# RG-LRU tail of the fused block rescheduled: block squares summed on VectorE before a shorter ones-matmul, with related steps of ScalarE, VectorE and TensorE moved

A Trainium2 kernel in raw Bass, reviewed for correctness before it was run.

## The reference

~~~python
import jax, jax.numpy as jnp
from jax import lax
import numpy as np
D_MODEL = 1024
BATCH = 1
SEQ = 512
DEPTH = 1
ATTN_HEADS = 8
HEAD_DIM = 64
ATTN_WIDTH = ATTN_HEADS * HEAD_DIM
ROT_DIM = HEAD_DIM // 4
ROPE_THETA = 500000.0
DILATED_PATTERNS = ((128, 1), (512, 4), (2048, 16))
Q_BLOCK = 128
LRU_WIDTH = D_MODEL - ATTN_WIDTH
LRU_BLOCKS = 8
LRU_BLOCK = LRU_WIDTH // LRU_BLOCKS
CONV_WIDTH = 4
LRU_C = 8.0
IN_WIDTH = 3 * ATTN_WIDTH + 2 * LRU_WIDTH
D_FF = 4 * D_MODEL
EPS = 1e-6
kernel_name = "hymba_style_rglru_dilated_attn_block"
def rms_norm(x, g):
    xf = x.astype(jnp.float32)
    y = xf * lax.rsqrt(jnp.mean(xf * xf, axis=-1, keepdims=True) + EPS)
    return (y * g.astype(jnp.float32)).astype(x.dtype)
def partial_rope(x, cos, sin):
    half = ROT_DIM // 2
    xf = x.astype(jnp.float32)
    x1 = xf[..., :half]
    x2 = xf[..., half:ROT_DIM]
    c = cos[None, :, None, :]
    s = sin[None, :, None, :]
    out = jnp.concatenate([x1 * c - x2 * s, x2 * c + x1 * s, xf[..., ROT_DIM:]], axis=-1)
    return out.astype(x.dtype)
def dilated_attention(q, k, v):
    B, S, H, Dh = q.shape
    scale = HEAD_DIM ** -0.5
    n_blocks = S // Q_BLOCK
    def one_block(start):
        qb = lax.dynamic_slice_in_dim(q, start, Q_BLOCK, axis=1)
        t = start + jnp.arange(Q_BLOCK)
        outs, lses = [], []
        for w, d in DILATED_PATTERNS:
            offs = jnp.arange(w // d + 1) * d
            idx = t[:, None] - offs[None, :]
            valid = idx >= 0
            idx = jnp.maximum(idx, 0)
            kg = jnp.take(k, idx, axis=1)
            vg = jnp.take(v, idx, axis=1)
            s = jnp.einsum('bqhd,bqnhd->bhqn', qb, kg,
                           preferred_element_type=jnp.float32) * scale
            s = jnp.where(valid[None, None], s, -jnp.inf)
            lse = jax.nn.logsumexp(s, axis=-1)
            p = jnp.exp(s - lse[..., None])
            o = jnp.einsum('bhqn,bqnhd->bqhd', p, vg.astype(jnp.float32))
            outs.append(o)
            lses.append(lse)
        alpha = jax.nn.softmax(jnp.stack(lses, axis=0), axis=0)
        alpha = jnp.transpose(alpha, (0, 1, 3, 2))[..., None]
        out = jnp.sum(alpha * jnp.stack(outs, axis=0), axis=0)
        return out.astype(q.dtype)
    starts = jnp.arange(n_blocks) * Q_BLOCK
    blocks = lax.map(one_block, starts)
    return jnp.transpose(blocks, (1, 0, 2, 3, 4)).reshape(B, S, H, Dh)
def _lin_comb(left, right):
    a1, b1 = left
    a2, b2 = right
    return a1 * a2, a2 * b1 + b2
def rg_lru_branch(xb, gate_in, conv_w, conv_b, w_r, b_r, w_i, b_i, lam):
    B, S, _ = xb.shape
    xp = jnp.pad(xb, ((0, 0), (CONV_WIDTH - 1, 0), (0, 0)))
    xc = conv_b + sum(xp[:, j:j + S] * conv_w[j] for j in range(CONV_WIDTH))
    xf = xc.astype(jnp.float32)
    xblk = xf.reshape(B, S, LRU_BLOCKS, LRU_BLOCK)
    r = jax.nn.sigmoid(jnp.einsum('bsnc,ncd->bsnd', xblk, w_r.astype(jnp.float32))
                       + b_r.astype(jnp.float32)).reshape(B, S, LRU_WIDTH)
    i = jax.nn.sigmoid(jnp.einsum('bsnc,ncd->bsnd', xblk, w_i.astype(jnp.float32))
                       + b_i.astype(jnp.float32)).reshape(B, S, LRU_WIDTH)
    log_a = -LRU_C * r * jax.nn.softplus(-lam.astype(jnp.float32))
    a = jnp.exp(log_a)
    bx = jnp.sqrt(-jnp.expm1(2.0 * log_a)) * (i * xf)
    _, h = lax.associative_scan(_lin_comb, (a, bx), axis=1)
    y = jax.nn.gelu(gate_in.astype(jnp.float32)) * h
    return y.astype(xb.dtype)
def setup_inputs(seed: int = 0) -> dict:
    key = jax.random.key(seed)
    ks = jax.random.split(key, 20)
    f32 = jnp.float32
    nrm = lambda k, shape, scale: jax.random.normal(k, shape, f32) * scale
    gain = lambda k, shape: 1.0 + 0.02 * jax.random.normal(k, shape, f32)
    x = jax.random.normal(ks[0], (BATCH, SEQ, D_MODEL), f32)
    u = jax.random.uniform(ks[9], (DEPTH, LRU_WIDTH), f32, 0.9, 0.999)
    a0 = u ** (1.0 / LRU_C)
    lru_lambda = jnp.log(a0) - jnp.log1p(-a0)
    return {
        "x": x,
        "norm1_g": gain(ks[1], (DEPTH, D_MODEL)),
        "w_in": nrm(ks[2], (DEPTH, D_MODEL, IN_WIDTH), D_MODEL ** -0.5),
        "conv_w": nrm(ks[3], (DEPTH, CONV_WIDTH, LRU_WIDTH), CONV_WIDTH ** -0.5),
        "conv_b": nrm(ks[4], (DEPTH, LRU_WIDTH), 0.02),
        "w_rgate": nrm(ks[5], (DEPTH, LRU_BLOCKS, LRU_BLOCK, LRU_BLOCK), LRU_BLOCK ** -0.5),
        "b_rgate": nrm(ks[6], (DEPTH, LRU_BLOCKS, LRU_BLOCK), 0.02),
        "w_igate": nrm(ks[7], (DEPTH, LRU_BLOCKS, LRU_BLOCK, LRU_BLOCK), LRU_BLOCK ** -0.5),
        "b_igate": nrm(ks[8], (DEPTH, LRU_BLOCKS, LRU_BLOCK), 0.02),
        "lru_lambda": lru_lambda,
        "attn_out_g": gain(ks[10], (DEPTH, ATTN_WIDTH)),
        "lru_out_g": gain(ks[11], (DEPTH, LRU_WIDTH)),
        "w_out": nrm(ks[12], (DEPTH, D_MODEL, D_MODEL), D_MODEL ** -0.5),
        "norm2_g": gain(ks[13], (DEPTH, D_MODEL)),
        "w_mlp_up": nrm(ks[14], (DEPTH, D_MODEL, D_FF), D_MODEL ** -0.5),
        "w_mlp_down": nrm(ks[15], (DEPTH, D_FF, D_MODEL), D_FF ** -0.5),
        "final_g": gain(ks[16], (D_MODEL,)),
    }
def reference(x, norm1_g, w_in, conv_w, conv_b, w_rgate, b_rgate, w_igate, b_igate,
              lru_lambda, attn_out_g, lru_out_g, w_out, norm2_g, w_mlp_up, w_mlp_down,
              final_g):
    B, S, _ = x.shape
    pos = jnp.arange(S, dtype=jnp.float32)
    inv_freq = ROPE_THETA ** (-jnp.arange(0, ROT_DIM, 2, dtype=jnp.float32) / ROT_DIM)
    ang = pos[:, None] * inv_freq[None, :]
    cos, sin = jnp.cos(ang), jnp.sin(ang)
    splits = [ATTN_WIDTH, 2 * ATTN_WIDTH, 3 * ATTN_WIDTH, 3 * ATTN_WIDTH + LRU_WIDTH]
    h = x
    for l in range(DEPTH):
        u = rms_norm(h, norm1_g[l])
        z = u @ w_in[l]
        q, k, v, xl, gl = jnp.split(z, splits, axis=-1)
        q = partial_rope(q.reshape(B, S, ATTN_HEADS, HEAD_DIM), cos, sin)
        k = partial_rope(k.reshape(B, S, ATTN_HEADS, HEAD_DIM), cos, sin)
        v = v.reshape(B, S, ATTN_HEADS, HEAD_DIM)
        attn = dilated_attention(q, k, v).reshape(B, S, ATTN_WIDTH)
        lru = rg_lru_branch(xl, gl, conv_w[l], conv_b[l], w_rgate[l], b_rgate[l],
                            w_igate[l], b_igate[l], lru_lambda[l])
        mixed = jnp.concatenate([rms_norm(attn, attn_out_g[l]),
                                 rms_norm(lru, lru_out_g[l])], axis=-1)
        h = h + mixed @ w_out[l]
        u = rms_norm(h, norm2_g[l])
        f = jnp.square(jax.nn.relu(u @ w_mlp_up[l]))
        h = h + f @ w_mlp_down[l]
    return rms_norm(h, final_g)
_drawn_inputs = setup_inputs
def setup_inputs(seed=0):
    import zlib
    import numpy as np
    out = dict(_drawn_inputs(seed))
    spreads = {}
    factors = {'b_rgate': 8.0,
     'b_igate': 8.0,
     'attn_out_g': 5.121,
     'lru_out_g': 5.056,
     'norm2_g': 3.597,
     'final_g': 2.856}
    for name, (base, spread) in spreads.items():
        noise = np.random.default_rng([zlib.crc32(name.encode()), seed]).standard_normal(out[name].shape)
        drawn = base * np.exp(spread * noise) if base else spread * noise
        out[name] = __import__('jax').numpy.asarray(drawn.astype(out[name].dtype))
    for name, factor in factors.items():
        out[name] = (out[name] * factor).astype(out[name].dtype)
    return out
~~~

## The kernel before

This version passed the check below.

Parts that the change does not touch are left out, as marked.

~~~python
import concourse.bass as bass
from concourse import mybir
from contextlib import ExitStack
SEQ, D_MODEL, D_FF = 512, 1024, 4096
HEADS, HEAD_DIM, ROT = 8, 64, 16
WIDTH = HEADS * HEAD_DIM
CONV_WIDTH = 4
EPS = 1e-6
P = 128
COLS = 512
TILES = SEQ // P
KB = D_MODEL // P
CB = WIDTH // P
UNIT_KB = 2
PANEL_UNITS = KB // UNIT_KB
RAW = 4
RING = 6
MLP_RING = 8
GROUP_FF = 1024
GROUPS = D_FF // GROUP_FF
PARAM_ROWS = CONV_WIDTH * CB + 5 * CB
MASKED = -1e30
IN_PANELS = [("q", 0), ("xl", 3), ("gl", 4), ("k", 1), ("v", 2)]
IN_UNITS = PANEL_UNITS * len(IN_PANELS)
IN_STEPS = TILES * len(IN_PANELS)
OUT_UNITS = 2 * PANEL_UNITS
MIX_UNITS = IN_UNITS + OUT_UNITS
GROUP_UNITS = 4 * PANEL_UNITS
GROUP_STEPS = 8
ITEMS = HEADS * TILES
BANKS = 4
def layer_kernel(nc, x, norm1_g, w_in, conv_w, conv_b, w_rgate, b_rgate, w_igate, b_igate, lru_lambda,
# ... lines 33 to 35 left out
    ALU, ACT, AX = mybir.AluOpType, mybir.ActivationFunctionType, mybir.AxisListType
# ... lines 37 to 41 left out
    with ctx:
        def sb(name, shape, dt=f32, stack=ctx):
            return stack.enter_context(nc.sbuf_tensor(name, shape, dt))
        def sem(name):
            return ctx.enter_context(nc.semaphore(name))
# ... lines 47 to 54 left out
        ident = sb("ident", [P, P])
        ones = sb("ones", [P, 1])
        minus_half = sb("minus_half", [P, TILES])
        bias8 = sb("bias8", [P, SEQ])
# ... lines 59 to 68 left out
        rstd = sb("rstd", [P, 5, TILES])
        lru_sq = sb("lru_sq", [P, TILES])
        neg_max = sb("neg_max", [P, ITEMS])
        denom = sb("denom", [P, ITEMS])
# ... lines 73 to 78 left out
        gelu_g = sb("gelu_g", [P, CB, SEQ], stack=first)
        conv_in = sb("conv_in", [P, CB, SEQ + CONV_WIDTH - 1], stack=first)
        first.close()
        lru_hi = sb("lru_hi", [P, CB, SEQ], f32r, stack=mixer)
# ... lines 83 to 105 left out
        ps = [ctx.enter_context(nc.psum_tensor(f"ps{2 * n}{2 * n + 1}", [P, 2 * COLS], f32)) for n in range(4)]
        def bank(b, cols=COLS):
            return ps[b // 2][:, (b % 2) * COLS:(b % 2) * COLS + cols]
        x_in = [sem(f"x_in{t}") for t in range(TILES)]
        raw_in = [sem(f"raw_in{s}") for s in range(RAW)]
        gain1_in, gain2_in, final_gain_in = sem("gain1_in"), sem("gain2_in"), sem("final_gain_in")
        tables_in, param_in, gate_w_in = sem("tables_in"), sem("param_in"), sem("gate_w_in")
        out_stored = [sem(f"out_stored{b}") for b in range(2)]
        pool_step, consts_ready, gate_w_clear = sem("pool_step"), sem("consts_ready"), sem("gate_w_clear")
        hi_done, lo_done, unit_used = sem("hi_done"), sem("lo_done"), sem("unit_used")
        step_done, in_evac, out_evac = sem("step_done"), sem("in_evac"), sem("out_evac")
        sq_done, rstd_ready = sem("sq_done"), sem("rstd_ready")
        row_normed, rows_turned = sem("row_normed"), sem("rows_turned")
        u_hi_done, u_ready = sem("u_hi_done"), sem("u_ready")
        dve_step, params_turned, params_ready, decay_ready = sem("dve_step"), sem("params_turned"), sem("params_ready"), sem("decay_ready")
        exp_lam = sem("exp_lam")
        roped, qk_turned, qk_evac = sem("roped"), sem("qk_turned"), sem("qk_evac")
        conv_done, gates_done, sig_done = sem("conv_done"), sem("gates_done"), sem("sig_done")
        a_done, tanh_done, a_sq_done, ix_done = sem("a_done"), sem("tanh_done"), sem("a_sq_done"), sem("ix_done")
        root_arg, root_done, y_done = sem("root_arg"), sem("root_done"), sem("y_done")
        y_sq_done, lru_hi_done, lru_ready = sem("y_sq_done"), sem("lru_hi_done"), sem("lru_ready")
        lru_sum_done, lru_sum_read, lru_rstd = sem("lru_sum_done"), sem("lru_sum_read"), sem("lru_rstd")
        scores_done, max_done, exp_done = sem("scores_done"), sem("max_done"), sem("exp_done")
        prob_turned, even_evac, odd_evac, pv_done = sem("prob_turned"), sem("even_evac"), sem("odd_evac"), sem("pv_done")
        att_out, att_sq, att_gained, att_turned = sem("att_out"), sem("att_sq"), sem("att_gained"), sem("att_turned")
        att_hi_done, att_ready, att_rstd = sem("att_hi_done"), sem("att_ready"), sem("att_rstd")
        sq2_done, rstd2_ready, row2_normed, rows2_turned = sem("sq2_done"), sem("rstd2_ready"), sem("row2_normed"), sem("rows2_turned")
        u2_hi_done, u2_ready = sem("u2_hi_done"), sem("u2_ready")
        up_done, up_free, down_done, down_free = sem("up_done"), sem("up_free"), sem("down_done"), sem("down_free")
        relu_done, squared, f_hi_done, f_ready = sem("relu_done"), sem("squared"), sem("f_hi_done"), sem("f_ready")
        mlp_unit_used = sem("mlp_unit_used")
        sq3_done, rstd3_ready, final_normed = sem("sq3_done"), sem("rstd3_ready"), sem("final_normed")
        def slot_of(n):
            if n < MIX_UNITS:
                return n % RING
            m = (n - MIX_UNITS) % MLP_RING
            return RING + m if m < 2 else (MIX_UNITS + m - MLP_RING) % RING
        def wait_unit_released(eng, n):
            if n < IN_UNITS:
                panel, q = divmod(n, PANEL_UNITS)
                if q == PANEL_UNITS - 1:
# ... lines 147 to 235 left out
        def _(pool):
# ... lines 237 to 242 left out
            then(pool.affine_select(out=ident[:, :], in_=ident[:, :], compare_op=ALU.not_equal, fill=1.0, base=0,
                                    pattern=[[-1, P]], channel_multiplier=1))
            then(pool.memset(ones[:, :], 1.0))
            then(pool.memset(minus_half[:, :], -0.5))
            then(pool.memset(prob_t[:, :, :], 0.0))
            pool.memset(conv_in[:, :, 0:CONV_WIDTH - 1], 0.0).then_inc(consts_ready, 1)
            def inverse_rms(kind, t, n, total, done):
                width = D_MODEL if kind in (N1, N2, FIN) else WIDTH
                then(pool.tensor_scalar(mean_sq[:, kind, t:t + n], total, 1.0 / width, EPS, ALU.mult, ALU.add))
                pool.tensor_tensor(rstd[:, kind, t:t + n], mean_sq[:, kind, t:t + n], minus_half[:, 0:n], ALU.pow)\
                    .then_inc(done, 1)
            def add_halves(kind, t):
                then(pool.tensor_tensor(sum_sq[:, kind, t:t + 1], sum_sq[:, kind, t:t + 1],
                                        sum_sq[:, kind, TILES + t:TILES + t + 1], ALU.add))
            def rope_tile(r):
                t = r % TILES
# ... lines 259 to 268 left out
                pool.tensor_tensor(z[:, :, 0:half], rope_tmp[:, 0, :, 0:half], rope_tmp[:, 1, :, 0:half], ALU.subtract)
                then(pool.tensor_tensor(z[:, :, half:ROT], rope_tmp[:, 0, :, half:ROT], rope_tmp[:, 1, :, half:ROT], ALU.add))
                pool.tensor_copy(z[:, 0:1, 0:1], z[:, 0:1, 0:1]).then_inc(roped, 1)
            for t in range(TILES):
# ... lines 273 to 281 left out
            for r in range(2 * TILES):
                rope_tile(r)
            pool.wait_ge(lru_sum_read, 1)
            inverse_rms(LRU, 0, TILES, lru_sq[:, :], lru_rstd)
            for t in range(TILES):
                pool.wait_ge(att_sq, t + 1)
# ... lines 288 to 299 left out
        def _(pe):
# ... lines 301 to 312 left out
            def turn_rows(src, pair, t, done):
                for kb in range(KB):
                    last = pe.transpose(ps[pair][:, kb * P:(kb + 1) * P], src[:, t % 2, kb * P:(kb + 1) * P], ident[:, :])
                last.then_inc(done, 1)
            def turn_qk(r):
                pe.wait_ge(roped, r + 1)
                if r >= 2:
                    pe.wait_ge(qk_evac, r - 1)
                for c in range(CB):
                    last = pe.transpose(bank(6 + r % 2)[:, c * P:(c + 1) * P], prob[:, r % 3, c * P:(c + 1) * P], ident[:, :])
                last.then_inc(qk_turned, 1)
            def gates(c):
                pe.wait_ge(conv_done, c + 1)
                if c == 0:
                    pe.wait_ge(gate_w_in, 64)
                else:
                    pe.wait_ge(sig_done, 2 * c)
                pe.matmul(bank(2), gate_w[:, 0, c, :], hidden[:, c, :], start=True, stop=True)
                pe.matmul(bank(3), gate_w[:, 1, c, :], hidden[:, c, :], start=True, stop=True).then_inc(gates_done, 1)
            def lru_sums():
                pe.wait_ge(qk_evac, 2 * TILES)
                for c in range(CB):
                    pe.wait_ge(y_sq_done, c + 1)
                    for t in range(TILES):
                        last = pe.matmul(bank(7)[:, c * TILES + t:c * TILES + t + 1], conv_in[:, c, t * P:(t + 1) * P],
                                         ones[:, :], start=True, stop=True)
                last.then_inc(lru_sum_done, 1)
            def scores(i):
                t, h = divmod(i, HEADS)
                e, n = h % 2 * HEAD_DIM, (t + 1) * P
                if h == 0:
                    pe.wait_ge(qk_evac, TILES + t + 1)
                if i >= 2:
                    pe.wait_ge(max_done, i - 1)
                pe.matmul(bank(2 + i % 2, n), qT[e:e + HEAD_DIM, h // 2, t * P:(t + 1) * P],
                          kT[e:e + HEAD_DIM, h // 2, 0:n], start=True, stop=True).then_inc(scores_done, 1)
            def turn_probs(i):
                pe.wait_ge(exp_done, i + 1)
                for kt in range(i // HEADS + 1):
                    last = pe.transpose(bank(4 + i % 2)[:, kt * P:(kt + 1) * P], prob[:, i % 3, kt * P:(kt + 1) * P], ident[:, :])
                last.then_inc(prob_turned, 1)
            def weighted_values(i):
                t, h = divmod(i, HEADS)
                pe.wait_ge(odd_evac if i % 2 else even_evac, i // 2 + 1)
                if i == 0:
                    pe.wait_ge(in_evac, IN_STEPS - TILES + 1)
                if h == 0 and t:
                    pe.wait_ge(in_evac, IN_STEPS - TILES + t + 1)
                if h == 0 and t == 1:
                    pe.wait_ge(lru_sum_read, 1)
                if h == 0 and t >= 2:
                    pe.wait_ge(att_ready, t - 1)
                for kt in range(t + 1):
                    last = pe.matmul(bank(6 + t % 2)[:, h * HEAD_DIM:(h + 1) * HEAD_DIM],
                                     prob_t[:, i % 2, kt * P:(kt + 1) * P],
                                     values[:, kt, h * HEAD_DIM:(h + 1) * HEAD_DIM], start=(kt == 0), stop=(kt == t))
                last.then_inc(pv_done, 1)
            def turn_att(t):
                pe.wait_ge(att_gained, t + 1)
                for c in range(CB):
                    last = pe.transpose(bank(6 + t % 2)[:, c * P:(c + 1) * P], att[:, 1, c * P:(c + 1) * P], ident[:, :])
                last.then_inc(att_turned, 1)
            def attention_hook(k):
                if 1 <= k <= ITEMS:
                    scores(k - 1)
                if 3 <= k <= ITEMS + 2:
# ... lines 379 to 390 left out
            for panel, (what, _) in enumerate(IN_PANELS):
                for m in range(TILES):
# ... lines 393 to 397 left out
                    for kb in range(KB):
# ... lines 399 to 402 left out
                        if what in ("xl", "gl"):
                            last = channel_major(bank(s % 2), kb, m, n, k, kb == 0, kb == KB - 1)
                        else:
                            last = token_major(bank(s % 2), u_hi, u_lo, kb, m, n, k, kb == 0, kb == KB - 1)
                        if kb == KB - 1:
                            last.then_inc(step_done, 1)
# ... lines 409 to 411 left out
                            continue
                        if what == "q" and q == 1 and m < TILES - 1:
                            turn_rows1(m + 1)
                        if what == "q" and m == 1 and q == 3:
                            pe.wait_ge(param_in, 96)
                            pe.transpose(bank(7)[:, 0:PARAM_ROWS], param_rows[:, :],
                                         ident[0:PARAM_ROWS, 0:PARAM_ROWS]).then_inc(params_turned, 1)
                        if what == "xl" and q == 0:
                            turn_qk(m)
                        if what == "xl" and q == 0 and m >= 2:
                            gates(m - 2)
                        if what == "xl" and q == 3 and m == 3:
                            gates(2)
                        if what == "gl" and q == 3 and m == 0:
                            gates(3)
                        if what == "k" and q == 2 and m >= 1:
                            turn_qk(TILES + m - 1)
                        if what == "v":
                            if m == 0 and q == 1:
                                turn_qk(2 * TILES - 1)
                            if m == 0 and q == 3:
                                lru_sums()
                            attention_hook(4 * m + q)
            for hf in range(2):
                for t in range(TILES):
                    r = TILES * hf + t
                    if r < 2:
                        pe.wait_ge(in_evac, IN_STEPS - 1 + r)
                    else:
                        pe.wait_ge(out_evac, r - 1)
                    if r == 0:
                        pe.wait_ge(lru_ready, CB)
                    for kb in range(CB):
                        q, k = divmod(kb, UNIT_KB)
                        n = IN_UNITS + 2 * hf + q
                        if t == 0 and k == 0:
                            pe.wait_ge(lo_done, n + 1)
                        last = token_major(bank(r % 2), lru_hi, lru_lo, kb, t, n, k, kb == 0, kb == CB - 1)
                        if kb == CB - 1:
                            last.then_inc(step_done, 1)
                        elif t == TILES - 1 and k == UNIT_KB - 1:
# ... lines 453 to 455 left out
            for t in range(TILES):
                pe.wait_ge(att_ready, t + 1)
                for hf in range(2):
                    r = 8 + 2 * t + hf
                    pe.wait_ge(out_evac, r - 1)
                    for kb in range(CB):
                        q, k = divmod(kb, UNIT_KB)
                        n = IN_UNITS + 4 + 2 * hf + q
                        if t == 0 and k == 0:
                            pe.wait_ge(lo_done, n + 1)
                        last = token_major(bank(r % 2), att_hi, att_lo, kb, t, n, k, kb == 0, kb == CB - 1)
                        if kb == CB - 1:
                            last.then_inc(step_done, 1)
# ... lines 469 to 478 left out
            with pe.Fori(0, GROUPS) as i:
                for j in range(4):
                    for m in range(TILES):
                        step = TILES * (j % 2) + m
                        pe.wait_ge(up_free if j < 2 else down_free, 8 * i + step + 1)
                        dst = bank((0 if j < 2 else BANKS) + step % BANKS)
                        for kb in range(KB):
                            q, k = divmod(kb, UNIT_KB)
# ... lines 487 to 500 left out
        def _(act):
            act.dma_start(gain[:, :], norm1_g[0:1, :].to_broadcast([P, D_MODEL])).then_inc(gain1_in, 16)
            def split_hi(n):
                act.wait_ge(raw_in[n % RAW], 16 * (n // RAW + 1))
                wait_split_slot(act, n)
# ... lines 506 to 516 left out
            def evacuate(s):
# ... lines 518 to 525 left out
                elif what == "xl":
                    if m == 0:
                        act.wait_ge(consts_ready, 1)
                    dst = conv_in[:, m, CONV_WIDTH - 1:]
                elif what == "gl":
                    dst = gelu_g[:, m, :]
                else:
                    if m == 0:
                        act.wait_ge(root_arg, CB)
                    dst = values[:, m, :]
                act.activation(dst, bank(s % 2), ACT.Gelu_apprx_tanh if what == "gl" else ACT.Copy).then_inc(in_evac, 1)
            def sigmoids(c):
                act.wait_ge(gates_done, c + 1)
                if c == 0:
                    act.wait_ge(params_ready, 1)
                act.activation(gate_r[:, c, :], bank(2), ACT.Sigmoid, bias=params[:, 24 + c:25 + c]).then_inc(sig_done, 1)
                act.activation(gate_in[:, c, :], bank(3), ACT.Sigmoid, bias=params[:, 28 + c:29 + c]).then_inc(sig_done, 1)
            def decays(c):
                act.wait_ge(sig_done, 2 * c + 2)
                act.activation(decay_a[:, c, :], gate_r[:, c, :], ACT.Exp, scale=decay[:, 0, c:c + 1]).then_inc(a_done, 1)
                act.activation(gate_r[:, c, :], gate_r[:, c, :], ACT.Tanh, scale=decay[:, 1, c:c + 1]).then_inc(tanh_done, 1)
            def roots(c):
                act.wait_ge(root_arg, c + 1)
                act.activation(conv_in[:, c, 0:SEQ], conv_in[:, c, 0:SEQ], ACT.Sqrt).then_inc(root_done, 1)
            def lru_output(c):
                act.wait_ge(y_done, c + 1)
                act.activation(conv_in[:, c, 0:SEQ], hidden[:, c, :], ACT.Square).then_inc(y_sq_done, 1)
            def lru_output_hi(c):
                act.wait_ge(y_done, CB)
                act.activation(lru_hi[:, c, :], hidden[:, c, :], ACT.Copy, scale=params[:, 32 + c:33 + c]).then_inc(lru_hi_done, 1)
            def exponentials(i):
                n = (i // HEADS + 1) * P
# ... lines 558 to 560 left out
            def attention_hook(k):
# ... lines 562 to 564 left out
                if 0 <= i < ITEMS and i % 2 == 0:
                    n = (i // HEADS + 1) * P
                    act.wait_ge(prob_turned, i + 1)
                    if i >= 2:
                        act.wait_ge(pv_done, i - 1)
                    act.activation(prob_t[:, 0, 0:n], bank(4, n), ACT.Copy).then_inc(even_evac, 1)
                if k >= 12 and (k - 12) % HEADS == 0 and (k - 12) // HEADS < TILES:
                    t = (k - 12) // HEADS
# ... lines 573 to 576 left out
                if k >= 15 and (k - 15) % HEADS == 0 and (k - 15) // HEADS < TILES:
                    t = (k - 15) // HEADS
                    act.wait_ge(att_turned, t + 1)
                    act.activation(att_hi[:, :, t * P:(t + 1) * P], bank(6 + t % 2).rearrange("p (c s) -> p c s", s=P),
                                   ACT.Copy).then_inc(att_hi_done, 1)
            def row_sum2(t, hf):
                act.wait_ge(out_evac, 8 + 2 * t + hf + 1)
                if t:
                    act.wait_ge(sq2_done, 2 * t + hf - 1)
                act.activation(prob_t[:, hf, :], xs[:, t, hf * COLS:(hf + 1) * COLS], ACT.Square,
                               accum_out=sum_sq[:, N2, TILES * hf + t:TILES * hf + t + 1]).then_inc(sq2_done, 1)
            row_sum1(0)
            split_hi(0)
            u_hi_tile(0, rows_turned, u_hi_done)
            split_hi(1)
            row_sum1(1)
            split_hi(2)
            split_hi(3)
            u_hi_tile(1, rows_turned, u_hi_done)
            row_sum1(2)
            row_sum1(3)
            for s in range(IN_STEPS):
                panel, m = divmod(s, TILES)
                n = PANEL_UNITS * (panel + 1)
                if m == 0:
                    split_hi(n)
                if m == 1:
                    split_hi(n + 1)
                if m == 3:
                    split_hi(n + 2)
                    split_hi(n + 3)
                if s == 8:
                    sigmoids(3)
                if panel == 4:
                    for q in range(4):
                        attention_hook(4 * m + q)
                if s in (1, 2):
                    u_hi_tile(s + 1, rows_turned, u_hi_done)
                evacuate(s)
                if s == 2:
                    act.wait_ge(params_ready, 1)
                    act.activation(small[:, 0, :], params[:, 20:24], ACT.Abs).then_inc(exp_lam, 1)
                    act.wait_ge(exp_lam, 1)
                    act.activation(small[:, 1, :], small[:, 0, :], ACT.Exp, scale=-1.0).then_inc(exp_lam, 1)
                if 5 <= s <= 7:
                    sigmoids(s - 5)
                if s == 11:
                    act.wait_ge(decay_ready, 1)
                    for c in range(CB):
                        decays(c)
                if s == 12:
                    for c in range(CB):
                        roots(c)
                if s in (13, 14):
                    lru_output(2 * s - 26)
                    lru_output(2 * s - 25)
                if s == 15:
                    for c in range(CB):
                        lru_output_hi(c)
            for r in range(8):
                n = IN_UNITS + 4
                if r == 0:
                    split_hi(n)
                if r == 2:
                    split_hi(n + 1)
                if r == 5:
                    split_hi(n + 2)
                if r == 6:
                    split_hi(n + 3)
                attention_hook(16 + 2 * r)
                attention_hook(17 + 2 * r)
            for r in range(8):
                attention_hook(32 + 2 * r)
                attention_hook(33 + 2 * r)
                if r == 1:
                    act.wait_ge(pv_done, ITEMS)
                if r % 2 and r < 7:
                    row_sum2(r // 2, 0)
                    row_sum2(r // 2, 1)
                if 2 <= r < 6:
                    split_hi(MIX_UNITS + r - 2)
                if r in (4, 6):
                    u_hi_tile(r // 2 - 2, rows2_turned, u2_hi_done)
# ... lines 660 to 669 left out
            def activate(i, u):
                act.wait_ge(up_done, 8 * i + u + 1)
                if not (isinstance(i, int) and 8 * i + u - 1 <= 0):
                    act.wait_ge(squared, 8 * i + u - 1)
                act.activation(relu[:, u % 2, :], bank(u % BANKS), ACT.Relu).then_inc(up_free, 1)
                act.wait_ge(up_free, 8 * i + u + 1 + BANKS)
                act.activation(f_hi[:, u, :], relu[:, u % 2, :], ACT.Square).then_inc(f_hi_done, 1)
            def to_up1(i, first):
                for m in range(TILES):
                    if first:
                        split_hi(MIX_UNITS + PANEL_UNITS + m)
                    else:
                        split_hi_mlp(i, 1, m)
                    activate(i, m)
            def to_down(i):
# ... lines 685 to 687 left out
                for m in range(TILES):
                    split_hi_mlp(i, 3, m)
            to_up1(0, True)
            with act.Fori(0, GROUPS - 1) as i:
                to_down(i)
# ... lines 693 to 706 left out
        def _(dve):
# ... lines 708 to 727 left out
            def softplus():
                lam, e, z, z2, poly, rl = params[:, 20:24], small[:, 1, :], small[:, 2, :], small[:, 3, :], small[:, 4, :], small[:, 5, :]
                then(dve.tensor_scalar(z, e, 2.0, None, ALU.add))
                then(dve.reciprocal(z, z))
                then(dve.tensor_tensor(z, z, e, ALU.mult))
                then(dve.tensor_tensor(z2, z, z, ALU.mult))
                then(dve.tensor_scalar(poly, z2, 1.0 / 19, None, ALU.mult))
                for k in range(8, 0, -1):
                    then(dve.scalar_tensor_tensor(poly, poly, 1.0 / (2 * k + 1), z2, ALU.add, ALU.mult))
                then(dve.scalar_tensor_tensor(poly, poly, 1.0, z, ALU.add, ALU.mult))
                then(dve.tensor_scalar(rl, lam, -1.0, 0.0, ALU.mult, ALU.max))
                then(dve.scalar_tensor_tensor(poly, poly, 2.0, rl, ALU.mult, ALU.add))
                dve.tensor_scalar(decay[:, 0, :], poly, -8.0, None, ALU.mult)
                then(dve.tensor_scalar(decay[:, 1, :], poly, 8.0, None, ALU.mult))
                dve.tensor_scalar(small[:, 6, :], poly, 1.0, None, ALU.mult).then_inc(decay_ready, 1)
            def evacuate_qk(r):
                dve.wait_ge(qk_turned, r + 1)
                t = r % TILES
                dst = qT if r < TILES else kT
                dve.tensor_copy(dst[:, :, t * P:(t + 1) * P], bank(6 + r % 2).rearrange("p (c s) -> p c s", s=P)).then_inc(qk_evac, 1)
            def conv(c):
                dve.wait_ge(in_evac, TILES + c + 1)
                then(dve.tensor_scalar(hidden[:, c, :], conv_in[:, c, 0:SEQ], params[:, c:c + 1], params[:, 16 + c:17 + c],
                                       ALU.mult, ALU.add))
                for j in range(1, CONV_WIDTH):
                    ins = dve.scalar_tensor_tensor(hidden[:, c, :], conv_in[:, c, j:j + SEQ], params[:, j * CB + c:j * CB + c + 1],
                                                   hidden[:, c, :], ALU.mult, ALU.add)
                    if j < CONV_WIDTH - 1:
                        then(ins)
                ins.then_inc(conv_done, 1)
            def root_argument(c):
                dve.wait_ge(a_done, c + 1)
                dve.tensor_tensor(conv_in[:, c, 0:SEQ], decay_a[:, c, :], decay_a[:, c, :], ALU.mult).then_inc(a_sq_done, 1)
                dve.wait_ge(a_sq_done, c + 1)
                dve.wait_ge(tanh_done, c + 1)
                dve.scalar_tensor_tensor(conv_in[:, c, 0:SEQ], conv_in[:, c, 0:SEQ], 1.0, gate_r[:, c, :], ALU.add, ALU.mult)\
                   .then_inc(root_arg, 1)
            def gated_input(c):
                dve.wait_ge(sig_done, 2 * c + 2)
                dve.tensor_tensor(gate_in[:, c, :], gate_in[:, c, :], hidden[:, c, :], ALU.mult).then_inc(ix_done, 1)
            def recurrence(c):
                dve.wait_ge(root_done, c + 1)
                dve.wait_ge(ix_done, c + 1)
                then(dve.tensor_tensor(gate_in[:, c, :], gate_in[:, c, :], conv_in[:, c, 0:SEQ], ALU.mult))
                then(dve.tensor_tensor_scan(hidden[:, c, :], decay_a[:, c, :], gate_in[:, c, :], 0.0, ALU.mult, ALU.add))
                dve.tensor_tensor(hidden[:, c, :], hidden[:, c, :], gelu_g[:, c, :], ALU.mult).then_inc(y_done, 1)
            def lru_output_lo(c):
                dve.wait_ge(lru_hi_done, c + 1)
                dve.scalar_tensor_tensor(lru_lo[:, c, :], hidden[:, c, :], params[:, 32 + c:33 + c],
                                         lru_hi[:, c, :].bitcast(f32), ALU.mult, ALU.subtract).then_inc(lru_ready, 1)
            def attention_hook(k):
                if k >= 12 and (k - 12) % HEADS == 0 and (k - 12) // HEADS < TILES:
                    t = (k - 12) // HEADS
                    dve.wait_ge(pv_done, HEADS * (t + 1))
                    if t:
                        dve.wait_ge(att_gained, t)
                    then(dve.reciprocal(inv_denom[:, HEADS * t:HEADS * (t + 1)], denom[:, HEADS * t:HEADS * (t + 1)]))
                    dve.tensor_tensor(att[:, 0, :].rearrange("p (h d) -> p h d", d=HEAD_DIM),
                                      bank(6 + t % 2).rearrange("p (h d) -> p h d", d=HEAD_DIM),
                                      inv_denom[:, HEADS * t:HEADS * (t + 1)].unsqueeze(2).to_broadcast([P, HEADS, HEAD_DIM]),
                                      ALU.mult).then_inc(att_out, 1)
                if 1 <= k <= ITEMS:
                    i = k - 1
                    t = i // HEADS
                    n = (t + 1) * P
                    dve.wait_ge(scores_done, i + 1)
                    if i == 0:
                        dve.wait_ge(tables_in, 48)
                    if i >= 3:
                        dve.wait_ge(prob_turned, i - 2)
                    dve.tensor_tensor_reduce(out=prob[:, i % 3, 0:n], in0=bank(2 + i % 2, n), in1=bias8[:, SEQ - n:SEQ],
                                             scale=-1.0 / HEAD_DIM ** 0.5, scalar=3e38, op0=ALU.add, op1=ALU.min,
                                             accum_out=neg_max[:, i:i + 1]).then_inc(max_done, 1)
                i = k - 3
                if 0 <= i < ITEMS and i % 2:
                    n = (i // HEADS + 1) * P
                    dve.wait_ge(prob_turned, i + 1)
                    if i >= 2:
                        dve.wait_ge(pv_done, i - 1)
                    dve.tensor_copy(prob_t[:, 1, 0:n], bank(5, n)).then_inc(odd_evac, 1)
                if k >= 15 and (k - 15) % HEADS == 0 and (k - 15) // HEADS < TILES:
                    t = (k - 15) // HEADS
                    dve.wait_ge(att_hi_done, t + 1)
                    dve.tensor_tensor(att_lo[:, :, t * P:(t + 1) * P], bank(6 + t % 2).rearrange("p (c s) -> p c s", s=P),
                                      att_hi[:, :, t * P:(t + 1) * P].bitcast(f32), ALU.subtract).then_inc(att_ready, 1)
            def add_output(r):
# ... lines 814 to 821 left out
                    dve.wait_ge(att_rstd, t + 1)
                dve.wait_ge(step_done, IN_STEPS + r + 1)
                part = xs[:, t, hf * COLS:(hf + 1) * COLS]
                dve.scalar_tensor_tensor(part, bank(r % 2), scale, part, ALU.mult, ALU.add).then_inc(out_evac, 1)
            dve.wait_ge(gain1_in, 16)
            norm_rows(N1, 0, normed1, rstd_ready, row_normed)
            split_lo(0)
            u_lo_tile(0, u_hi_done, u_ready)
            split_lo(1)
            norm_rows(N1, 1, normed1, rstd_ready, row_normed)
            split_lo(2)
            split_lo(3)
            u_lo_tile(1, u_hi_done, u_ready)
            norm_rows(N1, 2, normed1, rstd_ready, row_normed, rows_turned)
            norm_rows(N1, 3, normed1, rstd_ready, row_normed, rows_turned)
            for s in range(IN_STEPS):
                panel, m = divmod(s, TILES)
                n = PANEL_UNITS * (panel + 1)
                if s == 7:
                    evacuate_qk(3)
                    conv(2)
                if s in (1, 2):
                    u_lo_tile(s + 1, u_hi_done, u_ready)
                if m == 0:
                    split_lo(n)
                if m == 1:
                    split_lo(n + 1)
                if m == 3:
                    split_lo(n + 2)
                    split_lo(n + 3)
                if s == 1:
                    dve.wait_ge(params_turned, 1)
                    dve.tensor_copy(params[:, :], bank(7)[:, 0:PARAM_ROWS]).then_inc(params_ready, 1)
                if s == 3:
                    dve.wait_ge(exp_lam, 2)
                    softplus()
                if 4 <= s <= 6:
                    evacuate_qk(m)
                if s in (5, 6, 8):
                    conv(s - 5)
                if panel == 2:
                    gated_input(m)
                if panel == 3 and m >= 1:
                    evacuate_qk(TILES + m - 1)
                if s == 12:
                    for c in range(CB):
                        root_argument(c)
                if s in (13, 14):
                    recurrence(2 * s - 26)
                    recurrence(2 * s - 25)
                if panel == 4:
                    if m == 0:
                        evacuate_qk(2 * TILES - 1)
                    for q in range(4):
                        attention_hook(4 * m + q)
                    if m == 0:
                        dve.wait_ge(lru_sum_done, 1)
                        dve.tensor_reduce(lru_sq[:, :], bank(7)[:, 0:CB * TILES].rearrange("p (c t) -> p t c", t=TILES),
                                          AX.X, ALU.add).then_inc(lru_sum_read, 1)
                    if m == 1:
                        for c in range(CB):
                            lru_output_lo(c)
            for r in range(8):
                n = IN_UNITS + 4
                if r == 0:
                    split_lo(n)
                if r == 2:
                    split_lo(n + 1)
                if r == 5:
                    split_lo(n + 2)
                if r == 6:
                    split_lo(n + 3)
                attention_hook(16 + 2 * r)
                attention_hook(17 + 2 * r)
                add_output(r)
            for r in range(8):
                attention_hook(32 + 2 * r)
                attention_hook(33 + 2 * r)
                add_output(8 + r)
                if r in (2, 4, 6):
# ... lines 902 to 924 left out
            def add_down(i, d):
                hf, t = divmod(d, TILES)
                dve.wait_ge(down_done, 8 * i + d + 1)
                part = xs[:, t, hf * COLS:(hf + 1) * COLS]
                dve.tensor_tensor(part, bank(BANKS + d % BANKS), part, ALU.add).then_inc(down_free, 1)
            def to_up1(i, first):
                for m in range(TILES):
# ... lines 932 to 936 left out
            def to_down(i):
# ... lines 938 to 940 left out
                for m in range(TILES):
                    split_lo_mlp(i, 3, m)
                    add_down(i, m)
            to_up1(0, True)
            with dve.Fori(0, GROUPS - 1) as i:
                to_down(i)
# ... lines 947 to 959 left out
_INS = ["x", "norm1_g", "w_in", "conv_w", "conv_b", "w_rgate", "b_rgate", "w_igate", "b_igate", "lru_lambda",
        "attn_out_g", "lru_out_g", "w_out", "norm2_g", "w_mlp_up", "w_mlp_down", "final_g"]
def kernel(**inputs):
# ... lines 963 to 975 left out
    args = [nc.dram_tensor(n, a.shape, mybir.dt.from_np(a.dtype), kind="ExternalInput").ap() for n, a in arrays.items()]
    args.append(nc.dram_tensor("out_0_dram", (1, SEQ, D_MODEL), mybir.dt.float32, kind="ExternalOutput").ap())
# ... lines 978 to 980 left out
~~~

## The change

The change adds the four channel blocks' squared LRU outputs on VectorE, so TensorE needs four single-column matmuls instead of sixteen and the final reduce becomes a copy. It shifts the square roots, recurrences, squares and high-half outputs one step later. It also delays two weight splits on ScalarE until after the bank evacuation, and brings the last convolution ahead of a split on VectorE. The aim is to keep the projection panels fed while the LRU work fills gaps.

~~~diff
--- before.py
+++ after.py
@@ -122,9 +122,9 @@
         roped, qk_turned, qk_evac = sem("roped"), sem("qk_turned"), sem("qk_evac")
         conv_done, gates_done, sig_done = sem("conv_done"), sem("gates_done"), sem("sig_done")
         a_done, tanh_done, a_sq_done, ix_done = sem("a_done"), sem("tanh_done"), sem("a_sq_done"), sem("ix_done")
         root_arg, root_done, y_done = sem("root_arg"), sem("root_done"), sem("y_done")
-        y_sq_done, lru_hi_done, lru_ready = sem("y_sq_done"), sem("lru_hi_done"), sem("lru_ready")
+        y_sq_done, y_sq_added, lru_hi_done, lru_ready = sem("y_sq_done"), sem("y_sq_added"), sem("lru_hi_done"), sem("lru_ready")
         lru_sum_done, lru_sum_read, lru_rstd = sem("lru_sum_done"), sem("lru_sum_read"), sem("lru_rstd")
         scores_done, max_done, exp_done = sem("scores_done"), sem("max_done"), sem("exp_done")
         prob_turned, even_evac, odd_evac, pv_done = sem("prob_turned"), sem("even_evac"), sem("odd_evac"), sem("pv_done")
         att_out, att_sq, att_gained, att_turned = sem("att_out"), sem("att_sq"), sem("att_gained"), sem("att_turned")
@@ -329,14 +329,11 @@
                     pe.wait_ge(sig_done, 2 * c)
                 pe.matmul(bank(2), gate_w[:, 0, c, :], hidden[:, c, :], start=True, stop=True)
                 pe.matmul(bank(3), gate_w[:, 1, c, :], hidden[:, c, :], start=True, stop=True).then_inc(gates_done, 1)
             def lru_sums():
-                pe.wait_ge(qk_evac, 2 * TILES)
-                for c in range(CB):
-                    pe.wait_ge(y_sq_done, c + 1)
-                    for t in range(TILES):
-                        last = pe.matmul(bank(7)[:, c * TILES + t:c * TILES + t + 1], conv_in[:, c, t * P:(t + 1) * P],
-                                         ones[:, :], start=True, stop=True)
+                pe.wait_ge(y_sq_added, CB - 1)
+                for t in range(TILES):
+                    last = pe.matmul(bank(7)[:, t:t + 1], conv_in[:, 0, t * P:(t + 1) * P], ones[:, :], start=True, stop=True)
                 last.then_inc(lru_sum_done, 1)
             def scores(i):
                 t, h = divmod(i, HEADS)
                 e, n = h % 2 * HEAD_DIM, (t + 1) * P
@@ -354,8 +351,9 @@
             def weighted_values(i):
                 t, h = divmod(i, HEADS)
                 pe.wait_ge(odd_evac if i % 2 else even_evac, i // 2 + 1)
                 if i == 0:
+                    pe.wait_ge(qk_evac, 2 * TILES)
                     pe.wait_ge(in_evac, IN_STEPS - TILES + 1)
                 if h == 0 and t:
                     pe.wait_ge(in_evac, IN_STEPS - TILES + t + 1)
                 if h == 0 and t == 1:
@@ -428,9 +426,9 @@
                             turn_qk(TILES + m - 1)
                         if what == "v":
                             if m == 0 and q == 1:
                                 turn_qk(2 * TILES - 1)
-                            if m == 0 and q == 3:
+                            if m == 1 and q == 3:
                                 lru_sums()
                             attention_hook(4 * m + q)
             for hf in range(2):
                 for t in range(TILES):
@@ -597,15 +595,16 @@
             row_sum1(3)
             for s in range(IN_STEPS):
                 panel, m = divmod(s, TILES)
                 n = PANEL_UNITS * (panel + 1)
-                if m == 0:
+                if m == 0 and s != 12:
                     split_hi(n)
                 if m == 1:
                     split_hi(n + 1)
                 if m == 3:
                     split_hi(n + 2)
-                    split_hi(n + 3)
+                    if s != 15:
+                        split_hi(n + 3)
                 if s == 8:
                     sigmoids(3)
                 if panel == 4:
                     for q in range(4):
@@ -624,14 +623,18 @@
                     act.wait_ge(decay_ready, 1)
                     for c in range(CB):
                         decays(c)
                 if s == 12:
+                    split_hi(n)
+                if s == 13:
                     for c in range(CB):
                         roots(c)
-                if s in (13, 14):
-                    lru_output(2 * s - 26)
-                    lru_output(2 * s - 25)
                 if s == 15:
+                    split_hi(n + 3)
+                if s in (14, 15):
+                    lru_output(2 * s - 28)
+                    lru_output(2 * s - 27)
+                if s == 16:
                     for c in range(CB):
                         lru_output_hi(c)
             for r in range(8):
                 n = IN_UNITS + 4
@@ -770,8 +773,14 @@
                 dve.wait_ge(ix_done, c + 1)
                 then(dve.tensor_tensor(gate_in[:, c, :], gate_in[:, c, :], conv_in[:, c, 0:SEQ], ALU.mult))
                 then(dve.tensor_tensor_scan(hidden[:, c, :], decay_a[:, c, :], gate_in[:, c, :], 0.0, ALU.mult, ALU.add))
                 dve.tensor_tensor(hidden[:, c, :], hidden[:, c, :], gelu_g[:, c, :], ALU.mult).then_inc(y_done, 1)
+            def add_squares(c):
+                dve.wait_ge(y_sq_done, c + 1)
+                if c > 1:
+                    dve.wait_ge(y_sq_added, c - 1)
+                dve.tensor_tensor(conv_in[:, 0, 0:SEQ], conv_in[:, 0, 0:SEQ], conv_in[:, c, 0:SEQ], ALU.add)\
+                   .then_inc(y_sq_added, 1)
             def lru_output_lo(c):
                 dve.wait_ge(lru_hi_done, c + 1)
                 dve.scalar_tensor_tensor(lru_lo[:, c, :], hidden[:, c, :], params[:, 32 + c:33 + c],
                                          lru_hi[:, c, :].bitcast(f32), ALU.mult, ALU.subtract).then_inc(lru_ready, 1)
@@ -838,9 +847,10 @@
                 panel, m = divmod(s, TILES)
                 n = PANEL_UNITS * (panel + 1)
                 if s == 7:
                     evacuate_qk(3)
-                    conv(2)
+                if s in (7, 8):
+                    conv(s - 5)
                 if s in (1, 2):
                     u_lo_tile(s + 1, u_hi_done, u_ready)
                 if m == 0:
                     split_lo(n)
@@ -856,30 +866,30 @@
                     dve.wait_ge(exp_lam, 2)
                     softplus()
                 if 4 <= s <= 6:
                     evacuate_qk(m)
-                if s in (5, 6, 8):
+                if s in (5, 6):
                     conv(s - 5)
                 if panel == 2:
                     gated_input(m)
                 if panel == 3 and m >= 1:
                     evacuate_qk(TILES + m - 1)
                 if s == 12:
                     for c in range(CB):
                         root_argument(c)
-                if s in (13, 14):
-                    recurrence(2 * s - 26)
-                    recurrence(2 * s - 25)
+                if s in (14, 15):
+                    recurrence(2 * s - 28)
+                    recurrence(2 * s - 27)
                 if panel == 4:
                     if m == 0:
                         evacuate_qk(2 * TILES - 1)
+                        for c in range(1, CB):
+                            add_squares(c)
                     for q in range(4):
                         attention_hook(4 * m + q)
-                    if m == 0:
+                    if m == 1:
                         dve.wait_ge(lru_sum_done, 1)
-                        dve.tensor_reduce(lru_sq[:, :], bank(7)[:, 0:CB * TILES].rearrange("p (c t) -> p t c", t=TILES),
-                                          AX.X, ALU.add).then_inc(lru_sum_read, 1)
-                    if m == 1:
+                        dve.tensor_copy(lru_sq[:, :], bank(7)[:, 0:TILES]).then_inc(lru_sum_read, 1)
                         for c in range(CB):
                             lru_output_lo(c)
             for r in range(8):
                 n = IN_UNITS + 4
~~~

## The check

The check is the build for the chip, then a run in the instruction-level simulator with its race detector on. The run must end, and the outputs must be finite and agree with the reference within bounds. The ways it can end:

A. it passes
B. a data race: two accesses to the same memory (SBUF, PSUM or DRAM) that nothing orders, a PSUM bank conflict among them
C. a semaphore race: a wait that different increments can meet, or an increment or clear that is not ordered with a wait and can change what the wait sees
D. deadlock or hang: instructions wait on each other for ever, whether the build finds the cycle, the simulator stops, or the run times out
E. NaN or inf turns up in an output or on the way
F. wrong values: finite, but they differ from the reference by more than the check allows
G. a read of memory that was never written or still holds another tile's data, or an access out of bounds
H. the build refuses the kernel: no space, an operand or instruction that the hardware rules do not allow, or a check of the builder such as low-precision accumulation
I. the chip stops the program with an error

## The review, before the run

**conv_in and the new sum.** ScalarE writes squares in `lru_output(c)` and increments `y_sq_done`. `add_squares(1)` waits for 2, which covers blocks 0 and 1 because ScalarE runs in order. Calls 2 and 3 wait for `y_sq_done` 3 and 4, and for `y_sq_added` 1 and 2, so the in-place read-after-write on VectorE has a semaphore. There are three increments in all, and `pe.wait_ge(y_sq_added, CB - 1)` needs three. `recurrence(c)` reads the roots before `y_done`, so the squares cannot overwrite them early. Safe.

**Bank 7.** Its last earlier reader is `evacuate_qk(7)` on VectorE, which precedes `add_squares` in the same queue. `weighted_values(0)` should also have waited for `qk_evac` 8 by then: the visible hooks place it around hook 4 or 5, and `lru_sums` stands before hook 7. The copy waits for `lru_sum_done`. The next writer is `weighted_values(8)`, which waits for `lru_sum_read`. Safe.

**Bank 6.** The old `lru_sums` protected it with `qk_evac` 8. That wait now stands at `i == 0` in `weighted_values`, ahead of the first write. Safe.

**Matmul flags and shapes.** There are four matmuls with start and stop into separate columns, and none accumulates. By the Trainium skill's PSUM page, a first matmul clears status bits and not data, so the earlier columns survive. The result is [128 tokens, 1] per tile, summed over 128 partitions of the pre-summed squares. That equals the old total over 512 channels, and `lru_sq` keeps its [P, 4] layout.

**Weight splits.** ScalarE still issues 16, 17, 18, 19 in order, so `hi_done` counts keep their meaning.
- Split 16 now follows `evacuate(12)`, which needs PE step 12. That step uses units 12 to 15, all split during steps 8 to 11.
- Split 19 follows `evacuate(15)`. PE step 15 needs `turn_qk(6)`, hence `roped` 7 and `qk_evac` 5, the latter reached at VectorE step 13. VectorE blocking in `split_lo(19)` closes no cycle.

**Recurrence chain.**
- `decays` run at ScalarE step 11, `root_argument` at VectorE step 12 and `roots` at ScalarE step 13.
- Recurrences 0 and 1 run at VectorE step 14, with squares 0 and 1 at ScalarE step 14. Blocks 2 and 3 follow at step 15.
- In step 15 ScalarE issues split 19 before waiting for `y_done` 3. VectorE needs that split before recurrence 2, so the order is right.
- `add_squares` at VectorE step 16 needs only ScalarE step 15.

**Attention start.** ScalarE hooks 0 to 3 need PE step 16 and the VectorE hooks after `add_squares`. PE does not wait for the sum until step 17, and VectorE waits for `lru_sum_done` only after hook 7. No cycle.

**Convolution move.** The calls are conv(0) at 5, conv(1) at 6, conv(2) at 7 and conv(3) at 8, once each. conv(3) needs `in_evac` 8, from ScalarE step 7, and PE `gates(3)` comes later in step 8. Safe.

**lru_hi and lru_lo.** `lru_output_hi` still waits for all four `y_done`. `lru_output_lo` waits for `lru_hi_done` and follows the `lru_sum_done` wait.

**Least trust: overlays.** `conv_in` is now read until PE step 17 instead of 16, and most of the allocation is hidden. `values` and `prob_t` are written in that window. `values` is guarded by `root_arg`, which fits an overlay of `gate_r`. ScalarE has also seen `y_done` 4 before step 16. `prob_t` is cleared at start beside the `conv_in` pad, which suggests separate space. `att`, `att_hi` and `att_lo` are first written at hook 12 or later, after `lru_sums`.

**Numerics and build.** Only the fp32 summation order changes. Both inputs of the new add start on the same partition. One more semaphore fits in the 256 on the core, of which some are reserved.

Chances: A 92%, B 3%, C 0.5%, D 2%, E 0.3%, F 1%, G 0.5%, H 0.5%, I 0.2%.

Forecast: A

## The result

The version passed the check.

## An earlier try

An earlier version of this change deadlocked:

~~~text
DeadlockException: Deadlock detected!
simulate(): machine quiescent with 56 timeline(s) still parked — deadlock:
  core 0 I-1012: parked on DeviceAcquire { device: Engine { engine: PE, component: WAIT_STAGE }, role: OTHER, parts: DeviceParts { mask: 65535, mode: 0 } }
  core 0 I-1012: parked on SemWait { wait: SyncWait { sync_type: semaphore, id: 120, ant_name: Some("lo_done"), wait_mode: sem_ge_imm, wait_value: Some(20), wait_reg: None }, receive_overhead_ns: 29 }
  core 0 I-1013: parked on DeviceAcquire { device: Engine { engine: PE, component: WAIT_STAGE }, role: OTHER, parts: DeviceParts { mask: 65535, mode: 0 } }
  core 0 I-1014: parked on DeviceAcquire { device: Engine { engine: PE, component: WAIT_STAGE }, role: OTHER, parts: DeviceParts { mask: 65535, mode: 0 } }
  core 0 I-1015: parked on DeviceAcquire { device: Engine { engine: PE, component: WAIT_STAGE }, role: OTHER, parts: DeviceParts { mask: 65535, mode: 0 } }
  core 0 I-1016: parked on DeviceAcquire { device: Engine { engine: PE, component: WAIT_STAGE }, role: OTHER, parts: DeviceParts { mask: 65535, mode: 0 } }
[cut]
~~~

From that version to this one:

~~~diff
--- before.py
+++ after.py
@@ -622,23 +622,23 @@
                 if s == 11:
                     act.wait_ge(decay_ready, 1)
                     for c in range(CB):
                         decays(c)
                 if s == 12:
                     split_hi(n)
                 if s == 13:
                     for c in range(CB):
                         roots(c)
+                if s == 15:
+                    split_hi(n + 3)
                 if s in (14, 15):
                     lru_output(2 * s - 28)
                     lru_output(2 * s - 27)
-                if s == 15:
-                    split_hi(n + 3)
                 if s == 16:
                     for c in range(CB):
                         lru_output_hi(c)
             for r in range(8):
                 n = IN_UNITS + 4
                 if r == 0:
                     split_hi(n)
                 if r == 2:
                     split_hi(n + 1)
~~~

## Which parts matter

Each of these was run through the same check:

- the change without its part at lines 869 to 881 (from `if s in (13, 14):`) of the kernel before: deadlocked ("DeadlockException: Deadlock detected! / simulate(): machine quiescent with 58 timeline(s) still parked — deadlock: /   core 0 I-1048: parked on DeviceAcquire { device: Engine { engine: PE, component: WAIT_STAGE }, role: OTHER, parts: DeviceParts { mask: 65535, mode: 0 } }")

## Why

The version passes because each step that moved kept its partners in an order that closes no cycle. Two runs that failed show where that order is tight.

**Split 19 against the recurrences.** In ScalarE step 15 the new code runs `split_hi(n + 3)` (n is 16, so unit 19) and then `lru_output(2)`, which does `act.wait_ge(y_done, c + 1)` for 3. The third `y_done` comes from `recurrence(2)`, which VectorE issues in step 15 after `split_lo(n + 2)` and `split_lo(n + 3)`. So ScalarE gives VectorE the high part of unit 19 before it waits.

The earlier try had these two blocks the other way round. ScalarE stood at `lru_output(2)`, with split 19 behind it. VectorE stood at `split_lo(19)`, with `recurrence(2)` behind it. Each held what the other needed.

The tool text fits: TensorE was parked on `lo_done` with `wait_value: Some(20)`, the count for unit 19. The body of `split_lo` is not printed, so its wait for the high part is inferred. Swapping the two blocks is the only difference shown between the versions, and it removed the deadlock.

The swap is safe from the other side too. Split 19 now follows `evacuate(15)`. TensorE step 15 contains `turn_qk(6)`, which needs `qk_evac` 5. `evacuate_qk(4)` supplies that in VectorE step 13, ahead of `split_lo(19)`.

**Sum and its wait.** TensorE waits with `pe.wait_ge(y_sq_added, CB - 1)`, that is for 3. `for c in range(1, CB)` makes three calls of `add_squares`, one increment each. Within them, `dve.wait_ge(y_sq_added, c - 1)` orders each in-place addition after the one before.

The run without lines 869 to 881 keeps the old recurrence steps, drops the calls of `add_squares`, and leaves VectorE's wait for `lru_sum_done` in step 16. It deadlocked. Two causes are visible:
- Nothing increments `y_sq_added`, so `lru_sums` can never pass.
- VectorE waits for `lru_sum_done` after its hooks 0 to 3, when `max_done` is 3. TensorE reaches `lru_sums` only after its hook 6, where `scores(5)` needs `max_done` 4.

The text shown is cut before a semaphore is named, so it does not say which wait stopped TensorE first. The left-out part bundles several edits. The second cause alone was not run.

**PSUM banks 6 and 7.** The wait `pe.wait_ge(qk_evac, 2 * TILES)` left `lru_sums` and now guards `weighted_values(0)`, the first new writer of bank 6. For bank 7, `evacuate_qk(2 * TILES - 1)` precedes the additions in VectorE's order, and `lru_sums` waits for the last addition. The next writer, `weighted_values(8)`, still waits for `lru_sum_read`. Dropping the moved wait would remove the direct guard of bank 6 and leave the order to longer chains, such as the one through `max_done`; that was not run.

**The values.** The old code reduced sixteen columns over blocks. The new code sums blocks first and then sums partitions with `ones`. Both give one total per token in `[P, TILES]`, with another order of fp32 additions.

**Not settled.** The allocation lines after `first.close()` are mostly left out, so which later buffers share space with `conv_in` cannot be read here. In the passing run the race detector reported no collision among them, and the values stayed within the bounds.

## On a chip

The pass does not show the accuracy on a chip: the skill's ScalarE page says activations such as sqrt and exp come from spline tables with per-function error budgets, and nothing shown compares them with the simulator. Nor does it show a speedup; the skill's SBUF page says a VectorE instruction with two SBUF inputs, as `add_squares` has, contends with GpSimd instructions that read SBUF, and no timing is shown.

## The review in hindsight

The forecast was right. The step that decided it was: "In step 15 ScalarE issues split 19 before waiting for `y_done` 3. VectorE needs that split before recurrence 2, so the order is right." That is the pair of blocks whose reverse order deadlocked the earlier try.

The review also placed the `lru_sum_done` wait correctly: TensorE does not wait for the sum until step 17, and VectorE waits only after hook 7. The run with a part left out restores the old place of that wait, among other things, and deadlocks.

The review named the overlays of `conv_in` as the place of least trust, because most of the allocation is hidden; the pass does not show that this was misplaced. The failures shown, of other versions, were both deadlocks. The order of split 19 and `lru_output` could be read from the printed lines, apart from the inferred wait in `split_lo`.

## What to carry to other kernels

When work moves along an in-order engine queue, list every blocking wait it now passes, and check whether the work on another engine that must satisfy that wait needs something issued behind the wait. Here one swap of a weight split and a wait for the recurrences decided between a deadlock and a pass. When a new semaphore replaces an old handoff, count its increments and move the producer, the consumer and the reader of the result together.
